# A change to a kernel

A Trainium2 kernel in raw Bass. Each change is traced through the code before it is run; then its result is given, and at the end why.

## The inputs

From the reference program:

~~~python
D_MODEL = 1024
BATCH = 1
SEQ = 512
DEPTH = 2
HEAD_DIM = 64
RET_HEADS = 8
DIL_HEADS = 8
SB_HEADS = D_MODEL // HEAD_DIM
RET_WIDTH = RET_HEADS * HEAD_DIM
DIL_WIDTH = DIL_HEADS * HEAD_DIM
SB_WIDTH = SB_HEADS * HEAD_DIM
HYB_IN = 4 * RET_WIDTH + 3 * DIL_WIDTH
D_FF = 2816
BLOCK = 128
RET_CHUNK = 128
RET_ROPE_THETA = 10000.0
ROPE_THETA = 500000.0
ROPE_DIM = HEAD_DIM // 4
DILATED_PATTERNS = ((128, 1), (512, 4), (2048, 16))
NORM_EPS = 1e-6
GN_EPS = 1e-5
N_EVEN = (DEPTH + 1) // 2
N_ODD = DEPTH // 2
MIX_WIDTH = D_MODEL
POOL_WIDTH = D_MODEL // 2
POOL_WINDOWS = (2, 4, 8, 16)
POOL_GROUPS = len(POOL_WINDOWS)
POOL_GC = POOL_WIDTH // POOL_GROUPS
NSA_HEADS = (MIX_WIDTH - POOL_WIDTH) // HEAD_DIM
KV_GROUPS = 2
HEADS_PER_GROUP = NSA_HEADS // KV_GROUPS
N_BRANCH = 3
CMP_LEN = 32
CMP_STRIDE = 16
SEL_LEN = 64
SEL_TOPN = 16
WINDOW = 512
Q_BLOCK = 128
D_FF_2 = 4 * D_MODEL
ROPE_THETA_2 = 10000.0
EPS = 1e-6
NEG = -1e30
FORCED_SCORE = 1e4
def setup_inputs(seed=0):
    out = dict(first_inputs(seed))
    for name, value in second_inputs(seed + 1).items():
        if name != "x":
            out[name + "_2"] = value
    return out
def setup_inputs(seed=0):
    import zlib
    import numpy as np
    out = dict(_drawn_inputs(seed))
    spreads = {}
    factors = {'ffn1_norm': 3.903,
     'ffn2_norm': 5.185,
     'ret_gn': 6.666,
     'final_norm': 2.67,
     'b_mod_2': 2.736,
     'norm1_2': 6.794,
     'q_norm_2': 8.0,
     'k_norm_2': 8.0}
    for name, (base, spread) in spreads.items():
        noise = np.random.default_rng([zlib.crc32(name.encode()), seed]).standard_normal(out[name].shape)
        drawn = base * np.exp(spread * noise) if base else spread * noise
        out[name] = __import__('jax').numpy.asarray(drawn.astype(out[name].dtype))
    for name, factor in factors.items():
        out[name] = (out[name] * factor).astype(out[name].dtype)
    return out
~~~

## The kernel

This version passes the check below. Parts that the changes do not touch are left out, as marked.

~~~python
import numpy as np
import concourse.bass as bass
from concourse import mybir
from contextlib import ExitStack
ALIGN = 32
F32, F32R = mybir.dt.float32, mybir.dt.float32r
ALU = mybir.AluOpType
ACT = mybir.ActivationFunctionType
AX = mybir.AxisListType
T = 512
KT = 8
RING = 4
AHEAD = 3
# ... lines 14 to 16 left out
F1_0, HYB, F2_0, F1_1, STICK, F2_1, NSA_0, REL_0, NSA_1, REL_1 = range(10)
# ... lines 18 to 22 left out
    def up(self, key, by=1):
        self.count += by
        if not self.counted:
            assert key not in self.at, key
            self.at[key] = self.count
        assert self.at[key] == self.count
        return self.sem, by
# ... lines 30 to 34 left out
    def then_inc(self, sem, by):
        return self
# ... lines 37 to 39 left out
    def wait_ge(self, sem, value):
        if self.passed.get(sem, 0) < value:
            self.passed[sem] = value
            if self.eng is not None:
                self.eng.wait_ge(sem, value)
    def table(self, name):
        if self.table_set != name and self.eng is not None:
            self.eng.preload_act_table_set(name)
        self.table_set = name
# ... lines 49 to 52 left out
    def activation(self, o, a, f, **kw):
        return self.eng.activation(o, a, f, **kw) if self.eng is not None else Blank()
    def tensor_tensor(self, o, a, b, f):
        return self.eng.tensor_tensor(o, a, b, f) if self.eng is not None else Blank()
    def scalar_tensor_tensor(self, o, a, s, b, f, g):
        return self.eng.scalar_tensor_tensor(o, a, s, b, f, g) if self.eng is not None else Blank()
    def tensor_scalar(self, o, a, s, t, f, g=None):
        if self.eng is None:
            return Blank()
        return self.eng.tensor_scalar(o, a, s, t, f) if g is None else self.eng.tensor_scalar(o, a, s, t, f, g)
# ... lines 63 to 70 left out
    def tensor_tensor_scan(self, *a):
        return self.eng.tensor_tensor_scan(*a) if self.eng is not None else Blank()
    def tensor_copy(self, o, a):
        return self.eng.tensor_copy(o, a) if self.eng is not None else Blank()
    def memset(self, o, v):
        return self.eng.memset(o, v) if self.eng is not None else Blank()
# ... lines 77 to 83 left out
    def add(self, ap, size, pooled=False):
        self.src.append((ap, size))
        if pooled:
            self.pooled.add(len(self.src) - 1)
        return len(self.src) - 1
def plan_ffn(stream, win, wout):
    steps, folds = [], [(c, k) for c in range(6) for k in range(9)]
    def fold(n):
        for _ in range(n):
# ... lines 93 to 123 left out
    before = gate_up(0, None)
    before = gate_up(1, before)
    down(0, before)
    before = gate_up(2, None)
# ... lines 128 to 135 left out
    def unit():
        at[0] += 1
        return stream.add(w[at[0] - 1], 1024)
    steps = []
# ... lines 140 to 169 left out
    def out(half, d):
        k = (4, 0)[half] * 128
        return ("out", half, d, stream.add(wo[d, :, k:k + 512], 512))
# ... lines 173 to 181 left out
def plan_stick(stream, w, wo):
    at = [0]
    def unit():
        at[0] += 1
        return stream.add(w[at[0] - 1], 1024, True)
    steps = []
# ... lines 188 to 191 left out
    for j in range(4):
        steps.append(("v", 1, j, unit()))
        if j == 0:
            steps.append(("v evac", 0))
# ... lines 196 to 245 stand in the diff
    return steps
def plan_nsa(stream, w, wo):
    at = [0]
    def unit():
        at[0] += 1
        return stream.add(w[at[0] - 1], 1024)
    def out(d, k, n):
        return ("out", d, k, n, stream.add(wo[d, :, k * 128:(k + n) * 128], n * 128))
    steps = [("kv", j, unit()) for j in range(4)]
# ... lines 255 to 302 left out
    steps = []
    def up(p, before):
        t0 = 0
        if p == 0:
            units = [stream.add(w1[t], 1024) for t in range(4)]
            steps.append(("first", units))
            steps.extend([("evac", 0, 0), ("evac", 0, 1), ("evac", 0, 2)])
            t0, before = 4, (0, 3)
        for t in range(t0, 8):
            steps.append(("up", p, t, stream.add(w1[8 * p + t], 1024)))
            if before:
                steps.append(("evac",) + before)
            before = (p, t)
        return before
# ... lines 317 to 325 left out
    before = up(0, None)
    before = up(1, before)
    down(0, before)
    before = up(2, None)
    down(1, before)
    before = up(3, None)
# ... lines 332 to 334 left out
def two_block_kernel(nc, ins, out):
    with ExitStack() as ctx:
# ... lines 337 to 352 left out
        ps = ctx.enter_context(nc.psum_tensor("ps", [128, 8, T], F32))
# ... lines 354 to 360 left out
        rstd = sb("rstd", [128, T])
# ... lines 362 to 367 left out
        one = sb("one", [128, 2])
# ... lines 369 to 380 left out
        tmp = sb("tmp", [128, slots, T], offset=slots_at)
# ... lines 382 to 384 left out
        def B(b):
            return ps[:, b, :]
        def S(i):
            return tmp[:, i, :]
        def Sr(i):
            return tmpr[:, i, :]
        def region(main, small_):
            return main.rearrange("p s c -> p (s c)"), small_
        def block_of(reg, hd, j):
            if j == 2:
                return reg[1][:, 256 * hd:256 * hd + 256]
            c = 1024 * hd + (0, 512, None, 896)[j]
            return reg[0][:, c:c + T - 128 * j]
        PSCOL = (0, 0, 0, 384)
        stream = Stream()
        steps = {
            F1_0: plan_ffn(stream, ins["f1i"][0], ins["f1o"][0]),
            HYB: plan_hyb(stream, ins["hyb"], ins["hybo"]),
            F2_0: plan_ffn(stream, ins["f2i"][0], ins["f2o"][0]),
            F1_1: plan_ffn(stream, ins["f1i"][1], ins["f1o"][1]),
            STICK: plan_stick(stream, ins["sb"], ins["sbo"]),
# ... lines 406 to 413 left out
        def signal(name):
            every.append(Signal(ctx.enter_context(nc.semaphore(name))))
            return every[-1]
# ... lines 417 to 425 left out
        unit = signal("pe_unit")
# ... lines 427 to 431 left out
        rstd_up, rstd_t_up = signal("dve_rstd"), signal("dve_rstd_t")
        a_hi, a_lo = signal("act_a_hi"), signal("dve_a_lo")
# ... lines 434 to 441 left out
        score, low, ex, den, soft = (signal("pe_score"), signal("dve_low"), signal("act_ex"), signal("dve_den"),
                                     signal("dve_soft"))
        soft_pool = signal("pool_soft")
        turn, tee_a, tee_v, val = signal("pe_turn"), signal("act_tee"), signal("dve_tee"), signal("pe_val")
        rz, r_val, r_sq, r_var, r_rs, r_y, r_fin = (signal("dve_rz"), signal("pe_rval"), signal("act_r_sq"),
                                                    signal("pe_r_var"), signal("act_r_rs"), signal("dve_r_y"),
                                                    signal("dve_r_fin"))
# ... lines 449 to 456 stand in the diff
        n_sq, n_var, n_rs, n_new, n_nrm, n_sn, n_rot = (signal("act_n_sq"), signal("dve_n_var"), signal("act_n_rs"),
                                                        signal("dve_n_new"), signal("dve_n_nrm"), signal("dve_n_sn"),
# ... lines 459 to 472 left out
        def lo_of(u):
            return w_lo_pool[u] if u in stream.pooled else w_lo[u]
# ... lines 475 to 481 stand in the diff
               STICK: region(tmp[:, 45:49, :], S(49)),
               NSA_0: region(tmp[:, 24:28, :], S(28))}
        TEE[NSA_1] = TEE[NSA_0]
        DIL_BIAS, NSA_BIAS = S(47), S(35)
        DEC = (S(48), S(49))
        GROUPS = ((3,), (2, 0), (1,))
        def q_slots(i):
            return 33 + 4 * (i % 2), 32 + 4 * (i % 2)
        def k_slots(i):
# ... lines 491 to 533 left out
        def last_add(s, d, half=1):
            p = {F1_0: 2, HYB: 1, F2_0: 2, F1_1: 2, STICK: 1, F2_1: 2, NSA_0: 6, REL_0: 3, NSA_1: 6}[s - 1]
            return (s - 1, p, d) if half or finish_halves(s, d) == WHOLE else (s - 1, p, d, "half")
        unit_at, bank_of = {}, {}
        def look_up():
            for s in steps:
                n = -1
                for step in steps[s]:
                    kind = step[0]
                    if kind == "first":
                        for m, u in enumerate(step[1:] if s in FFN else step[1]):
                            n += 1
                            bank_of[u] = n
                            unit_at[s, ("gate", "up")[m] if s in FFN else "up", 0, 0 if s in FFN else m] = u
                    elif kind in ("gate", "up", "down") and len(step) == 4:
                        n += 1
                        bank_of[step[3]] = n % (6 if s in FFN else 8)
                        unit_at[(s,) + step[:3]] = step[3]
                    elif kind == "gate":
                        bank_of[step[2]] = step[1] % 2
                        unit_at[s, "gate", step[1]] = step[2]
                    elif kind == "v":
                        unit_at[s, "v", step[1]] = step[3]
# ... lines 557 to 564 stand in the diff
                        unit_at[(s,) + step[:2]] = step[2]
                    elif kind == "out" and s in (HYB, STICK):
                        n += 1
                        _, half, d, u = step
                        unit_at[s, "out", half, d] = u
# ... lines 570 to 586 stand in the diff
            return small[:, n, 0:16] if what == "kv" else small[:, 9 + n, 0:2]
        def pe_program(pe):
            free = {b: [] for b in range(8)}
            def claim(b):
                for sig, key in free[b]:
                    pe.wait_ge(*sig[key])
                free[b] = []
            def h_of(s):
                return lambda k: (hh[:, k, :], hl[:, k, :], h_hi, (s, k), h_lo, (s, k))
# ... lines 596 to 598 left out
            def product(b, u, mov, ks, start, stop, at=0):
                c = u % RING
                for n, k in enumerate(ks):
                    mh, ml, sig_h, key_h, sig_l, key_l = mov(k)
                    w = slice((k - at) * 128, (k - at + 1) * 128)
                    pe.wait_ge(*w_hi[u])
                    pe.wait_ge(*sig_h[key_h])
                    pe.matmul(B(b), wh[:, c, w], mh, start=start and n == 0, stop=False)
                    pe.wait_ge(*lo_of(u))
                    pe.matmul(B(b), wl[:, c, w], mh, start=False, stop=False)
                    pe.wait_ge(*sig_l[key_l])
                    m = pe.matmul(B(b), wh[:, c, w], ml, start=False, stop=stop and n == len(ks) - 1)
                return m
# ... lines 612 to 649 left out
            def triangle_turn(s, i, z, hd, kts, b, sig, c0=0):
                for kt in kts:
                    c = c0 + PSCOL[kt]
                    for t in range(kt, 4):
                        src = block_of(z, hd, 3 - t)[:, kt * 128:(kt + 1) * 128]
                        m = pe.transpose(ps[:, b, c + (t - kt) * 128:c + (t - kt + 1) * 128], src, ident[:, :])
                return m
            def values(o, tees, v, start, stop):
                for kt in range(4):
                    for hd in range(2):
                        m = pe.matmul(ps[64 * hd:64 * hd + 64, o, kt * 128:T], v(kt, hd), block_of(tees, hd, kt),
                                      start=start and kt == 0, stop=stop and kt == 3)
                return m
# ... lines 663 to 704 left out
            def hyb(s):
                for step in steps[s]:
# ... lines 707 to 721 left out
                    elif kind == "score":
# ... lines 723 to 738 left out
                        else:
                            for g, js in enumerate(((0,), (1, 3), (2,))):
                                bs = ((2, 3), (4, 5), (2, 3))[g]
# ... lines 742 to 750 left out
                    elif kind == "turn":
# ... lines 752 to 763 left out
                        triangle_turn(s, i, Z[s][0], 1, (2,), 0, turn, 256).then_inc(*turn.up((s, i, 4)))
                        free[0] = [(tee_a, (s, i, 4))]
                    elif kind == "val":
                        i = step[1]
                        pe.wait_ge(*tee_a[s, i, 4])
                        pe.wait_ge(*v_up[s, 0, 3])
                        claim(6)
                        values(6, TEE[s], lambda kt, hd: vd[:, kt, (2 * i + hd) * 64:(2 * i + hd) * 64 + 64],
                               True, True).then_inc(*val.up((s, i)))
# ... lines 773 to 789 left out
                    elif kind == "gate":
# ... lines 791 to 793 left out
                        product(b, u, h_of(s), range(KT), True, True).then_inc(*unit.up(u))
                        free[b] = [(g_up, n)]
                    elif kind == "out":
                        _, half, d, u = step
                        out_proj(s, u, d, range(4 - 4 * half, 8 - 4 * half), half)
            def stick(s):
                for step in steps[s]:
                    kind = step[0]
                    if kind == "v":
                        _, half, j, u = step
                        bks = [4 * half + t for t in range(4)]
                        tokens(s, j, u, bks)
                        if j == 3:
                            for t in range(4):
# ... lines 808 to 826 stand in the diff
                        pe.wait_ge(*qk_lo_pool[s, i, 0])
# ... lines 828 to 834 stand in the diff
                            c = PSCOL[3 - t]
                            pair_product([ps[:, b, c:c + n] for b in bs], q, slice(t * 128, n), k, slice(0, n), t != 0, False,
                                         skip_group_check=True)
                        for t in group:
                            c = PSCOL[3 - t] + t * 128
                            for hd in range(2):
                                m = pe.matmul(ps[:, bs[hd], c:c + 128], masks[:, 1, :], masks[:, 0, :], start=False,
# ... lines 842 to 873 stand in the diff
            def norm_halves(s):
                pe.wait_ge(*filled["ones"])
# ... lines 876 to 898 left out
            def nsa(s):
                l = (s - NSA_0) // 2
                norm_halves(s)
                for step in steps[s]:
# ... lines 903 to 910 left out
                    elif kind == "gates":
                        u = step[1]
                        claim(0)
                        product(0, u, h_of(s), range(KT), True, True).then_inc(*unit.up(u))
# ... lines 915 to 1064 left out
            def rel(s):
                norm_halves(s)
                for step in steps[s]:
                    kind = step[0]
                    if kind == "first":
# ... lines 1070 to 1084 left out
                        for t, (b, u) in enumerate(four):
                            product(b, u, h_of(s), range(KT - 2, KT), False, True).then_inc(*unit.up(u))
                            free[b] = [(sq_up, (s, 0, t))]
                    elif kind == "up":
# ... lines 1089 to 1091 left out
                        product(b, u, h_of(s), range(KT), True, True).then_inc(*unit.up(u))
                        free[b] = [(sq_up, (s, p, t))]
                    elif kind == "down":
# ... lines 1095 to 1097 left out
                        product(b, u, a_of(s, p), range(KT), True, True).then_inc(*unit.up(u))
# ... lines 1099 to 1103 left out
            stick(STICK)
            ffn(F2_1)
            nsa(NSA_0)
            rel(REL_0)
            nsa(NSA_1)
# ... lines 1109 to 1114 stand in the diff
                n = stream.src[u][1]
                act.wait_ge(*raw_in[u % RING][u])
                if u >= RING:
                    act.wait_ge(*unit[u - RING])
                act.activation(wh[:, u % RING, 0:n], raw[:, u % RING, 0:n], ACT.Copy).then_inc(*w_hi.up(u))
            def norm_tile(s, d):
# ... lines 1121 to 1124 left out
                act.activation(hh[:, d, :], x[:, d, :], ACT.Copy, scale=gains[:, gain_of[s], d:d + 1]).then_inc(*h_hi.up((s, d)))
# ... lines 1126 to 1128 left out
            def sum_tile(s, d):
# ... lines 1130 to 1135 left out
                if s == NSA_0:
                    if 3 <= d < 6:
                        act.wait_ge(*ssum2_up[d - 3])
                    for n, c in enumerate(finish_halves(s, d)):
                        act.activation(S(square2_slot(d))[:, c], x[:, d, c], ACT.Square,
                                       scale=gains[:, 6, d:d + 1]).then_inc(*square2.up((s, d, n)))
# ... lines 1142 to 1148 left out
            def norm(s, b, b_t=None):
# ... lines 1150 to 1152 left out
                act.activation(S(41), B(b), ACT.Sqrt, bias=eps[:, 0:1]).then_inc(*root.up((s, 0)))
                if b_t is not None:
                    act.wait_ge(*msq_t[s])
                    act.activation(rstd_t[:, :], ps[:, b_t, 0:8], ACT.Sqrt, bias=eps[:, 0:1]).then_inc(*root_t.up(s))
            def norm_halves(s):
                act.table(EXP)
                if s == NSA_0:
                    for n, c in enumerate(HALVES):
                        act.wait_ge(*h_fine["var", n])
                        act.activation(S(32)[:, c], S(32)[:, c], ACT.Ln).then_inc(*root.up((s, n)))
# ... lines 1163 to 1173 left out
            def modulated(s):
                l, half = (s - NSA_0) // 2, (s - NSA_0) % 2
                act.wait_ge(*mod_done[2 * l + half, 1])
                for d in range(KT):
                    parts = HALVES if d == 0 else WHOLE
                    for n, c in enumerate(parts):
                        act.wait_ge(*h_scaled[s, d, n])
                        i = act.activation(hh[:, d, c], S(scaled_slots(d)[0])[:, c], ACT.Identity,
                                           scale=mod[:, l, 3 * half + 1, d:d + 1], bias=mod[:, l, 3 * half, d:d + 1])
# ... lines 1183 to 1190 left out
            def mix(s, slot, b, ready):
                act.wait_ge(*ready)
                act.activation(a0h[:, slot, :], B(b), ACT.Copy).then_inc(*a_hi.up((s, 0, slot)))
# ... lines 1194 to 1213 left out
            def hyb(s):
                for step in steps[s]:
# ... lines 1216 to 1220 left out
                    elif kind == "v evac":
                        half = step[1]
                        act.wait_ge(*rstd_t_up[s])
                        act.wait_ge(*unit[unit_at[s, "v", half]])
                        for t in range(4):
                            act.activation((vd, vr)[half][:, t, :], B(4 * half + t), ACT.Copy,
                                           scale=rstd_t[:, 2 * t:2 * t + 1]).then_inc(*v_up.up((s, half, t)))
# ... lines 1228 to 1258 left out
                    elif kind == "rval":
                        i = step[1]
                        if i == 4:
                            act.wait_ge(*val[s, 3])
                        act.wait_ge(*r_val[i])
                        act.activation(r_y_of(i), B(6 + i % 2), ACT.Square).then_inc(*r_sq.up(i))
                    elif kind == "var":
# ... lines 1266 to 1268 left out
                        act.activation(r_y_of(i), B(4), ACT.Ln, bias=eps[:, 1:2]).then_inc(*r_rs.up((i, 0)))
                        act.wait_ge(*r_rs[i, 0])
                        act.activation(r_y_of(i), r_y_of(i), ACT.Exp, scale=-0.5).then_inc(*r_rs.up((i, 1)))
# ... lines 1272 to 1278 left out
                    elif kind == "fin":
                        i = step[1]
                        act.wait_ge(*r_fin[i])
                        act.activation(a0h[:, i - 4, :], r_y_of(i), ACT.Copy).then_inc(*a_hi.up((s, 0, i - 4)))
# ... lines 1283 to 1286 left out
            def stick(s):
                for step in steps[s]:
# ... lines 1289 to 1293 left out
                    elif kind == "v evac":
                        half = step[1]
                        act.wait_ge(*rstd_t_up[s])
                        act.wait_ge(*unit[unit_at[s, "v", half]])
# ... lines 1298 to 1336 stand in the diff
                        tile(s + 1, step[2])
            def nsa(s):
                norm_halves(s)
                modulated(s)
                act.table(EXP)
                for step in steps[s]:
# ... lines 1343 to 1345 left out
                    elif kind in ("kv norm", "q norm"):
                        what = kind[:-5]
                        act.wait_ge(*unit[unit_at[s, "v", int(what == "q")]])
                        n, b0, o = (256, 0, 0) if what == "kv" else (512, 4, 4)
                        for t in range(4):
# ... lines 1351 to 1354 left out
                            if what == "kv":
                                act.activation(vsw[:, t, :], ps[:, t, 256:512], ACT.Copy).then_inc(*v_up.up((s, 0, t)))
                        norm_root(s, what)
                    elif kind == "turn kv":
# ... lines 1359 to 1361 left out
                        act.activation(kTh[:, :, t * 128:(t + 1) * 128], ps[:, b, 0:256].rearrange("p (n t) -> p n t", t=128),
                                       ACT.Copy).then_inc(*kt_hi.up((s, t)))
                    elif kind == "gates":
                        weights(step[1] + AHEAD)
                        act.wait_ge(*unit[step[1]])
                        act.activation(gate_row_s[0:32, :], ps[0:32, 0, :], ACT.Copy).then_inc(*gate_row.up(s))
                    elif kind == "gate turn":
                        act.wait_ge(*gate_t_mm[s])
                        act.activation(gate_s[:, :].rearrange("p (t c) -> p t c", c=24),
                                       ps[:, 3, 0:128].rearrange("p (t c) -> p t c", c=32)[:, :, 0:24], ACT.Exp,
                                       scale=-1.0).then_inc(*gate_ex.up(s))
                    elif kind == "window":
                        weights(step[2] + AHEAD)
                    elif kind == "copies":
                        kv = step[1]
                        b = (0, 3)[kv]
                        act.wait_ge(*unit[unit_at[s, "window", kv]])
# ... lines 1379 to 1387 left out
                    elif kind == "squeeze":
# ... lines 1389 to 1391 left out
                        act.activation(tmp[ROWS[kv], SIL, 256:320], ps[ROWS[kv], (1, 3)[kv], 0:64], ACT.Exp,
                                       scale=-1.0).then_inc(*sig_ex.up((s, kv)))
# ... lines 1394 to 1517 left out
        def dve_program(dve):
            def weights(u):
                if u >= units or u in stream.pooled:
                    return
                n = stream.src[u][1]
                c = u % RING
                dve.wait_ge(*w_hi[u])
                if u >= RING:
                    dve.wait_ge(*unit[u - RING])
                dve.tensor_tensor(wl[:, c, 0:n], raw[:, c, 0:n], f32(wh[:, c, 0:n]), ALU.subtract).then_inc(*w_lo.up(u))
# ... lines 1528 to 1533 left out
            def add(s, p, d, u, scale, last):
                b = bank_of[u]
                dve.wait_ge(*unit[u])
                if last and d == KT - 1 and s + 1 >= NSA_0:
                    for n, c in enumerate(HALVES):
                        dve.scalar_tensor_tensor(x[:, d, c], ps[:, b, c], scale, x[:, d, c], ALU.mult, ALU.add).then_inc(
                            *x_add.up((s, p, d) if n else (s, p, d, "half")))
                else:
                    dve.scalar_tensor_tensor(x[:, d, :], B(b), scale, x[:, d, :], ALU.mult, ALU.add).then_inc(*x_add.up((s, p, d)))
                if last:
                    norm_lo(s + 1, d)
# ... lines 1545 to 1614 left out
            def mix_lo(s, slot, src):
                dve.wait_ge(*a_hi[s, 0, slot])
                dve.tensor_tensor(a0l[:, slot, :], src, f32(a0h[:, slot, :]), ALU.subtract).then_inc(*a_lo.up((s, 0, slot)))
# ... lines 1618 to 1628 left out
            def hyb(s):
                shuf_r = [(i + 16) % 32 for i in range(32)]
                shuf_d = [(i + 8) % 16 if i < 16 else i for i in range(32)]
                for step in steps[s]:
# ... lines 1633 to 1686 left out
                    elif kind == "score":
# ... lines 1688 to 1694 left out
                        for g, js in enumerate(((0,), (1, 3), (2,))):
                            bs = ((2, 3), (4, 5), (2, 3))[g]
                            dve.wait_ge(*score[s, i, g])
# ... lines 1698 to 1706 left out
                    elif kind == "gate":
# ... lines 1708 to 1710 left out
                        dve.tensor_tensor(sg[:, n, :], B(n % 2), rstd[:, :], ALU.mult).then_inc(*g_up.up(n))
                    elif kind == "fin":
# ... lines 1713 to 1718 left out
                        mix_lo(s, i - 4, r_y_of(i))
                    elif kind == "out":
                        weights(step[3] + AHEAD)
# ... lines 1722 to 1727 stand in the diff
                for step in steps[s]:
                    kind = step[0]
                    if kind == "v":
                        weights(step[3] + AHEAD)
# ... lines 1732 to 1790 stand in the diff
                        _, half, d = step
                        add(s, half, d, unit_at[s, "out", half, d], 1.0, half == 1)
# ... lines 1793 to 1801 left out
            def modulated(s):
                l, half = (s - NSA_0) // 2, (s - NSA_0) % 2
                for d in range(KT):
# ... lines 1805 to 1819 left out
                    dve.tensor_tensor(hl[:, d, :], S(j), f32(hh[:, d, :]), ALU.subtract).then_inc(*h_lo.up((s, d)))
# ... lines 1821 to 2085 left out
        def pool_program(pool):
            def weights(u):
                if u not in stream.pooled:
                    return
                n, c = stream.src[u][1], u % RING
                pool.wait_ge(*w_hi[u])
                pool.wait_ge(*unit[u - RING])
                pool.tensor_tensor(wl[:, c, 0:n], raw[:, c, 0:n], f32(wh[:, c, 0:n]), ALU.subtract).then_inc(*w_lo_pool.up(u))
# ... lines 2094 to 2142 left out
            def hyb(s):
                for step in steps[s]:
                    kind = step[0]
                    if kind == "norm":
                        pool.wait_ge(*tab_in["rope"]["rope"])
                        pool.wait_ge(*rstd_up[s, 0])
                        for i in (2, 3, 0, 1):
                            pool.tensor_tensor(tabs[:, i, :], tabs[:, i, :], rstd[:, :], ALU.mult).then_inc(*tabs_up.up(i))
# ... lines 2151 to 2159 left out
                        tile(s + 1, step[2])
            def stick(s):
                for step in steps[s]:
# ... lines 2163 to 2169 stand in the diff
                        hi, lo = (q_slots, k_slots)[w](i)
                        pool.wait_ge(*qk_hi[s, i, w])
                        pool.tensor_tensor(Sr(lo), S(lo), f32(Sr(hi)), ALU.subtract).then_inc(*qk_lo_pool.up((s, i, w)))
# ... lines 2173 to 2270 left out
        def sp_program(sp):
            def weights(u):
                if u >= units:
                    return
                src, n = stream.src[u]
                if u >= RING:
                    sp.wait_ge(*lo_of(u - RING))
                sp.dma_start(raw[:, u % RING, 0:n], src).then_inc(*raw_in[u % RING].up(u, 16))
            def mod_load(f, n):
# ... lines 2280 to 2282 left out
                sp.dma_start(S(43 + n % 3), ins["w_mod"][l, k * 128:(k + 1) * 128, c * T:(c + 1) * T]).then_inc(
                    *mod_in[n % 3].up((f, n), 16))
            def table(name, dst, src, key):
                sp.dma_start(dst, src).then_inc(*tab_in[name].up(key, 16))
# ... lines 2287 to 2323 left out
            def stick(s):
                for step in steps[s]:
                    kind = step[0]
                    if kind == "v":
                        weights(step[3] + LEAD)
# ... lines 2329 to 2335 stand in the diff
            def nsa(s):
                l = (s - NSA_0) // 2
# ... lines 2338 to 2340 left out
                table("rope2", S(38), ins["rope2"], s)
                table("gain", tmp[:, 39, 0:256], ins["qk_gain"][l], s)
                table("nsm", nsm[:, 0:292], ins["nsa_small"][l], s)
                table("w1", tmp[:, 24:28, :], ins["cmp_w1"][l].rearrange("p a j e -> p (a j e)").rearrange("p (s c) -> p s c", c=T), s)
# ... lines 2345 to 2485 left out
    for kind, p in HYB_UNITS:
# ... lines 2487 to 2504 left out
        kc, ks, kw, vc, vs, vw = [kv[:, i * 128:(i + 1) * 128] for i in range(6)]
# ... lines 2506 to 2543 left out
~~~

## The check

Each version is built for the chip and then run in the instruction-level simulator with its race detector on. The run must end, and the outputs must be finite and agree with the reference within bounds. A version can fail by a data race, a semaphore race, a deadlock, NaN or inf, wrong values, a read of memory that it has not written, or a refusal by the build. The simulator fills memory that was never written with NaN and refuses most reads of bytes that still belong to an earlier tile.

## Change 1, to the kernel above

~~~diff
--- before.py
+++ after.py
@@ -196,50 +196,30 @@
     def out(half, d):
         k = half * 512
         return ("out", half, d, stream.add(wo[d, :, k:k + 512], 512))
-    for i in range(11):
-        dense = i < 8
-        if dense:
-            steps.append(("q", i, unit()))
-        elif i == 8:
-            steps.append(out(0, 0))
-        elif i == 9:
-            steps += [out(0, 3), out(0, 4), ("add", 0, 3)]
+    for i in range(10):
+        steps += [("q", i, unit())] if i < 8 else [out(0, 4 * i - 32), out(0, 4 * i - 31), ("add", 0, 4 * i - 32)]
         if i == 0:
             steps.append(("v evac", 1))
-        if i >= 3:
-            steps.append(("val", i - 3))
+        if i >= 2:
+            steps.append(("turn", i - 2))
+        if i < 8:
+            steps.append(("split", i, 0))
+        else:
+            steps.append(("add", 0, 4 * i - 31))
         if 1 <= i <= 8:
-            steps.append(("ch", i - 1, 0))
-        if 2 <= i <= 9:
-            steps.append(("turn", i - 2, 0))
-        if dense:
-            steps.append(("split", i, 0))
-            u = unit()
-            steps.append(("ka", i, u))
-        elif i == 8:
-            steps += [("add", 0, 0), out(0, 1)]
-        elif i == 9:
-            steps += [out(0, 5), ("add", 0, 4), out(0, 6), ("add", 0, 5)]
+            steps += [("ch", i - 1, g) for g in range(3)]
+        if i < 8:
+            steps.append(("k", i, unit()))
         if 1 <= i <= 8:
-            steps.append(("sub", i - 1, 0))
-            steps.append(("ch", i - 1, 1))
-        if dense:
-            steps.append(("kb", i, u))
-        elif i == 8:
-            steps += [("add", 0, 1), out(0, 2)]
-        if 2 <= i <= 9:
-            steps.append(("turn", i - 2, 1))
-        if 1 <= i <= 8:
-            steps.append(("sub", i - 1, 1))
-            steps.append(("ch", i - 1, 2))
-        if dense:
-            steps.append(("split", i, 1))
-        elif i == 8:
-            steps.append(("add", 0, 2))
-        elif i == 9:
-            steps += [out(0, 7), ("add", 0, 6), ("add", 0, 7)]
-        if 1 <= i <= 8:
-            steps.append(("sub", i - 1, 2))
+            steps += [("sub", i - 1, g) for g in range(3)]
+        if i >= 8:
+            steps += [out(0, 4 * i - 30), out(0, 4 * i - 29)]
+        if i < 8:
+            steps += [("k evac", i), ("split", i, 1)]
+        if i >= 2:
+            steps.append(("val", i - 2))
+        if i >= 8:
+            steps += [("add", 0, 4 * i - 30), ("add", 0, 4 * i - 29)]
     for d in range(KT):
         steps += [out(1, d)] + ([("add", 1, d - 1)] if d else [])
     steps.append(("add", 1, 7))
@@ -449,8 +429,8 @@
         g_up, g_silu = signal("dve_g"), signal("act_g_silu")
         mask_up = signal("dve_mask")
         qk_up = signal("dve_qk")
-        s_cap, s_ln, s_suf, s_sub, s_ex = (signal("dve_s_cap"), signal("act_s_ln"), signal("dve_s_suf"),
-                                           signal("dve_s_sub"), signal("act_s_ex"))
+        s_stay, s_left, s_take, s_zero = (signal("act_s_stay"), signal("dve_s_left"), signal("dve_s_take"),
+                                          signal("dve_s_zero"))
         half_msq2, h_scaled, h_fine, root2, k_up = (signal("pe_msq2"), signal("dve_h_scaled"), signal("dve_h_fine"),
                                                     signal("act_root2"), signal("act_k"))
         mean_v = signal("dve_mean")
@@ -475,7 +455,7 @@
         vr, vd, sg, tabs = (tmp[:, 4 * i:4 * i + 4, :] for i in range(4, 8))
         vs = tmp[:, 16:24, :].rearrange("p (t a) d -> p t (a d)", a=2)
         Z = {HYB: [region(tmp[:, 42:46, :], S(46))] * 2,
-             STICK: [region(tmp[:, 40:44, :], S(44)), region(tmp[:, 27:31, :], S(31))],
+             STICK: [region(tmp[:, 40:44, :], S(44))],
              NSA_0: [region(tmp[:, 38:42, :], S(42)), region(tmp[:, 43:47, :], S(47))]}
         Z[NSA_1] = Z[NSA_0]
         TEE = {HYB: region(mix_tmp[:, 0:4, :], mix_tmp[:, 8, :]),
@@ -557,8 +537,8 @@
                     elif kind == "rope":
                         unit_at[s, "rope", step[1], step[2]] = step[3]
                         bank_of[step[3]] = step[2]
-                    elif s == STICK and kind in ("q", "kb"):
-                        unit_at[s, "qk", step[1], int(kind == "kb")] = step[2]
+                    elif s == STICK and kind in ("q", "k"):
+                        unit_at[s, "qk", step[1], int(kind == "k")] = step[2]
                     elif kind in ("kv", "q"):
                         unit_at[s, "v", int(kind == "q")] = step[2]
                     elif kind in ("window", "pooled"):
@@ -570,17 +550,17 @@
                         if s == HYB:
                             bank_of[u] = (0, 1, 2, 3, 5)[n % 5]
                         else:
-                            bank_of[u] = 0 if n < 4 else (2, 3, 4, 5, 0)[n % 5]
+                            bank_of[u] = (0, 7, 0, 1, 0, 7, 0, 2)[d] if half == 0 else (3, 4, 5, 0, 1, 2)[d % 6]
                     elif kind == "out":
                         n += 1
                         _, d, k, _, u = step
                         unit_at[s, "out", k, d] = u
                         bank_of[u] = (0, 7)[n % 2] if k < 6 else (0, 2, 3, 4, 5)[n % 5]
         look_up()
-        def group_of(reg, hd, g):
-            if g == 2:
-                return reg[1][:, 256 * hd:256 * hd + 256]
-            return reg[0][:, 1024 * hd + 512 * g:1024 * hd + 512 * g + 512]
+        STICK_BANKS = ((6, 7), (2, 3), (4, 5))
+        def left_of(hd, g, t):
+            c = PSCOL[3 - t]
+            return tmp[:, 25 + 2 * (g % 2) + hd, c:c + (t + 1) * 128]
         def small_at(what, n):
             if what == "q":
                 return small[:, 3 + 2 * n:5 + 2 * n, :].rearrange("p a c -> p (a c)")
@@ -808,19 +788,12 @@
                                 free[bks[t]] = [(v_up, (s, half, t))]
                     elif kind == "norm":
                         norm(s, 6, 7)
-                    elif kind == "q":
+                    elif kind in ("q", "k"):
                         _, i, u = step
-                        claim(0)
-                        product(0, u, h_of(s), range(KT), True, True).then_inc(*unit.up(u))
-                        free[0] = [(qk_up, (i, 0))]
-                    elif kind == "ka":
-                        _, i, u = step
-                        claim(0)
-                        product(0, u, h_of(s), range(KT // 2), True, False)
-                    elif kind == "kb":
-                        _, i, u = step
-                        product(0, u, h_of(s), range(KT // 2, KT), False, True).then_inc(*unit.up(u))
-                        free[0] = [(qk_up, (i, 1))]
+                        b = int(kind == "k")
+                        claim(b)
+                        product(b, u, h_of(s), range(KT), True, True).then_inc(*unit.up(u))
+                        free[b] = [(qk_up, (i, b))]
                     elif kind == "ch":
                         _, i, g = step
                         group = GROUPS[g]
@@ -828,7 +801,7 @@
                         pe.wait_ge(*qk_lo_pool[s, i, 1])
                         pe.wait_ge(*mask_up[0])
                         q, k = ([Sr(n) for n in slots_of(i)] for slots_of in (q_slots, k_slots))
-                        bs = ((2, 3), (4, 5))[(3 * i + g) % 2]
+                        bs = STICK_BANKS[g]
                         claim(bs[0]), claim(bs[1])
                         for t in group:
                             n = (t + 1) * 128
@@ -842,32 +815,31 @@
                                               stop=t == group[-1], skip_group_check=True)
                         m.then_inc(*score.up((s, i, g)))
                         for hd in range(2):
-                            free[bs[hd]] = [(s_sub, (i, g, hd))]
+                            free[bs[hd]] = [(s_stay, (i, g, hd))]
                     elif kind == "turn":
-                        _, i, hd = step
+                        i = step[1]
                         pe.wait_ge(*consts["ident"]["ident"])
-                        pe.wait_ge(*s_ex[i, 2, hd])
-                        z = Z[s][i % 2]
-                        if hd == 1:
-                            claim(1)
-                            triangle_turn(s, i, z, 0, (2,), 1, turn)
-                            triangle_turn(s, i, z, 1, (2,), 1, turn, 256).then_inc(*turn.up((s, i, 4)))
-                            free[1] = [(tee_a, (s, i, 4))]
-                        claim(6)
-                        triangle_turn(s, i, z, hd, (0,), 6, turn).then_inc(*turn.up((s, i, 2 * hd)))
-                        free[6] = [(tee_v, (s, i, 2 * hd))]
-                        claim(7)
-                        triangle_turn(s, i, z, hd, (1, 3), 7, turn).then_inc(*turn.up((s, i, 2 * hd + 1)))
-                        free[7] = [(tee_a, (s, i, 2 * hd + 1))]
+                        pe.wait_ge(*s_take[i, 2, 1])
+                        z, n = Z[s][0], 0
+                        for hd in range(2):
+                            for kts, b in (((0,), 2 + 2 * hd), ((1, 3), 3 + 2 * hd)):
+                                claim(b)
+                                triangle_turn(s, i, z, hd, kts, b, turn).then_inc(*turn.up((s, i, n)))
+                                free[b] = [(tee_v if n in (1, 3) else tee_a, (s, i, n))]
+                                n += 1
+                        claim(1)
+                        triangle_turn(s, i, z, 0, (2,), 1, turn)
+                        triangle_turn(s, i, z, 1, (2,), 1, turn, 256).then_inc(*turn.up((s, i, 4)))
+                        free[1] = [(tee_a, (s, i, 4))]
                     elif kind == "val":
                         i = step[1]
-                        pe.wait_ge(*tee_a[s, i, 3])
-                        pe.wait_ge(*tee_v[s, i, 2])
+                        pe.wait_ge(*tee_a[s, i, 4])
+                        pe.wait_ge(*tee_v[s, i, 3])
                         pe.wait_ge(*v_up[s, 1, 3])
-                        claim(1)
-                        values(1, TEE[s], lambda kt, hd: vs[:, kt, (2 * i + hd) * 64:(2 * i + hd) * 64 + 64],
+                        claim(6)
+                        values(6, TEE[s], lambda kt, hd: vs[:, kt, (2 * i + hd) * 64:(2 * i + hd) * 64 + 64],
                                True, True).then_inc(*val.up((s, i)))
-                        free[1] = [(a_lo, (s, 0, i))]
+                        free[6] = [(a_lo, (s, 0, i))]
                     elif kind == "out":
                         _, half, d, u = step
                         out_proj(s, u, d, range(4 * half, 4 * half + 4), half)
@@ -1109,6 +1081,7 @@
             rel(REL_1)
         def act_program(act):
             SILU, SQRT, EXP = "silu_and_others", "sqrt_and_others", "natural_log_exp_and_others"
+            SIGMOID = "sigmoid_and_others"
             def weights(u):
                 if u >= units:
                     return
@@ -1298,39 +1271,31 @@
                         for t in range(4):
                             act.activation(vs[:, t, half * T:(half + 1) * T], B(4 * half + t), ACT.Copy,
                                            scale=rstd_t[:, 2 * t:2 * t + 1]).then_inc(*v_up.up((s, half, t)))
-                    elif kind in ("q", "kb"):
+                    elif kind in ("q", "k"):
                         weights(step[2] + AHEAD)
                     elif kind == "split":
                         _, i, w = step
                         qk_split(s, i, w, qk_up[i, w])
                     elif kind == "ch":
                         _, i, g = step
-                        act.table(EXP)
+                        act.table(SIGMOID)
                         w = (512, 512, 256)[g]
+                        act.wait_ge(*score[s, i, g])
                         for hd in range(2):
-                            l = tmp[:, 25 + hd, 0:w]
-                            act.wait_ge(*s_cap[i, g, hd])
-                            act.activation(l, l, ACT.Exp).then_inc(*s_ln.up((i, g, hd, 0)))
-                            act.wait_ge(*s_ln[i, g, hd, 0])
-                            act.activation(l, l, ACT.Ln, bias=1.0).then_inc(*s_ln.up((i, g, hd, 1)))
-                    elif kind == "sub":
-                        _, i, g = step
-                        for hd in range(2):
-                            z = group_of(Z[s][i % 2], hd, g)
-                            act.wait_ge(*s_sub[i, g, hd])
-                            act.activation(z, z, ACT.Exp).then_inc(*s_ex.up((i, g, hd)))
+                            if g == 2 or i:
+                                act.wait_ge(*s_take[(i, 0, hd) if g == 2 else (i - 1, 1, hd) if g else (i - 1, 2, hd)])
+                            act.activation(tmp[:, 25 + 2 * (g % 2) + hd, 0:w], ps[:, STICK_BANKS[g][hd], 0:w], ACT.Sigmoid,
+                                           scale=-1.0).then_inc(*s_stay.up((i, g, hd)))
                     elif kind == "turn":
-                        _, i, hd = step
-                        if hd == 0 and i:
+                        i = step[1]
+                        if i:
                             act.wait_ge(*val[s, i - 1])
-                        if hd == 1:
-                            act.wait_ge(*turn[s, i, 4])
-                            act.activation(TEE[s][1], B(1), ACT.Copy).then_inc(*tee_a.up((s, i, 4)))
-                        act.wait_ge(*turn[s, i, 2 * hd + 1])
-                        act.activation(TEE[s][0][:, 1024 * hd + 512:1024 * hd + 1024], B(7),
-                                       ACT.Copy).then_inc(*tee_a.up((s, i, 2 * hd + 1)))
+                        for n in (0, 2, 4):
+                            act.wait_ge(*turn[s, i, n])
+                            o = TEE[s][0][:, 512 * n:512 * n + 512] if n < 4 else TEE[s][1]
+                            act.activation(o, B((2, 3, 4, 5, 1)[n]), ACT.Copy).then_inc(*tee_a.up((s, i, n)))
                     elif kind == "val":
-                        mix(s, step[1], 1, val[s, step[1]])
+                        mix(s, step[1], 6, val[s, step[1]])
                     elif kind == "out":
                         weights(step[3] + AHEAD)
                     elif kind == "add" and step[1] == 1:
@@ -1722,6 +1687,19 @@
                     elif kind == "add":
                         _, half, d = step
                         add(s, half, d, unit_at[s, "out", half, d], 1.0, half == 1)
+            def qk_evac(i, w):
+                u = unit_at[STICK, "qk", i, w]
+                o = (q_slots, k_slots)[w](i)[1]
+                if i >= 2:
+                    dve.wait_ge(*score[STICK, i - 2, 2])
+                dve.wait_ge(*mask_up[0])
+                dve.wait_ge(*rstd_up[STICK, 0])
+                dve.wait_ge(*unit[u])
+                if w == 0:
+                    m = dve.scalar_tensor_tensor(S(o), B(0), 0.125, rstd[:, :], ALU.mult, ALU.mult)
+                else:
+                    m = dve.tensor_tensor(S(o), B(1), rstd[:, :], ALU.mult)
+                m.then_inc(*qk_up.up((i, w)))
             def stick(s):
                 dve.wait_ge(*tab_in["sbmask"]["sbmask"])
                 dve.tensor_copy(masks[:, :, :].rearrange("p a b -> p (a b)"), tmp[:, 32, 0:256]).then_inc(*mask_up.up(0))
@@ -1732,59 +1710,47 @@
                     elif kind == "norm":
                         norm(s)
                         norm_t(s)
-                    elif kind in ("q", "kb"):
-                        _, i, u = step
-                        w = int(kind == "kb")
-                        weights(u + AHEAD)
-                        o = (q_slots, k_slots)[w](i)[1]
-                        if i >= 2:
-                            dve.wait_ge(*score[s, i - 2, 2])
-                        if i == w == 0:
-                            dve.wait_ge(*mask_up[0])
                         dve.wait_ge(*rstd_up[s, 0])
-                        dve.wait_ge(*unit[u])
-                        if w == 0:
-                            m = dve.scalar_tensor_tensor(S(o), B(0), 0.125, rstd[:, :], ALU.mult, ALU.mult)
-                        else:
-                            m = dve.tensor_tensor(S(o), B(0), rstd[:, :], ALU.mult)
-                        m.then_inc(*qk_up.up((i, w)))
-                    elif kind == "ch":
-                        _, i, g = step
-                        w = (512, 512, 256)[g]
-                        bs = ((2, 3), (4, 5))[(3 * i + g) % 2]
-                        dve.wait_ge(*score[s, i, g])
                         for hd in range(2):
-                            dve.tensor_scalar(tmp[:, 25 + hd, 0:w], ps[:, bs[hd], 0:w], 30.0, None,
-                                              ALU.min).then_inc(*s_cap.up((i, g, hd)))
+                            for j in range(4):
+                                n = T - 128 * j
+                                m = dve.memset(block_of(Z[s][0], hd, j)[:, n - 1:n], 0.0)
+                        m.then_inc(*s_zero.up(0))
+                    elif kind == "q":
+                        weights(step[2] + AHEAD)
+                        qk_evac(step[1], 0)
+                    elif kind == "k":
+                        weights(step[2] + AHEAD)
+                    elif kind == "k evac":
+                        qk_evac(step[1], 1)
                     elif kind == "sub":
                         _, i, g = step
-                        w = (512, 512, 256)[g]
-                        bs = ((2, 3), (4, 5))[(3 * i + g) % 2]
-                        if g == 0 and i >= 2:
-                            dve.wait_ge(*turn[s, i - 2, 3])
+                        if g == 0 and i:
+                            dve.wait_ge(*turn[s, i - 1, 4])
                         for hd in range(2):
-                            reg = Z[s][i % 2]
-                            z, zb = group_of(reg, hd, g), ps[:, bs[hd], 0:w]
-                            dve.wait_ge(*s_ln[i, g, hd, 1])
-                            dve.tensor_tensor(z, zb, tmp[:, 25 + hd, 0:w], ALU.max).then_inc(
-                                *s_suf.up((i, g, hd, "top")))
-                            dve.wait_ge(*s_suf[i, g, hd, "top"])
+                            dve.wait_ge(*s_stay[i, g, hd])
+                            for t in GROUPS[g]:
+                                o = left_of(hd, g, t)[:, ::-1]
+                                m = dve.tensor_tensor_scan(o, o, one[:, 0:1].to_broadcast([128, (t + 1) * 128]), 1.0, ALU.mult,
+                                                           ALU.mult)
+                            m.then_inc(*s_left.up((i, g, hd)))
+                            dve.wait_ge(*s_left[i, g, hd])
                             for t in GROUPS[g]:
                                 n = (t + 1) * 128
-                                o = block_of(reg, hd, 3 - t)[:, ::-1]
-                                m = dve.tensor_tensor_scan(o, one[:, 0:1].to_broadcast([128, n]), o, 0.0, ALU.mult, ALU.add)
-                            m.then_inc(*s_suf.up((i, g, hd)))
-                            dve.wait_ge(*s_suf[i, g, hd])
-                            dve.tensor_tensor(z, zb, z, ALU.subtract).then_inc(*s_sub.up((i, g, hd)))
+                                left = left_of(hd, g, t)
+                                m = dve.tensor_tensor(block_of(Z[s][0], hd, 3 - t)[:, 0:n - 1], left[:, 1:n], left[:, 0:n - 1],
+                                                      ALU.subtract)
+                            m.then_inc(*s_take.up((i, g, hd)))
                     elif kind == "turn":
-                        _, i, hd = step
-                        if hd == 0 and i:
+                        i = step[1]
+                        if i:
                             dve.wait_ge(*val[s, i - 1])
-                        dve.wait_ge(*turn[s, i, 2 * hd])
-                        dve.tensor_scalar(TEE[s][0][:, 1024 * hd:1024 * hd + 512], B(6), 1.0, None,
-                                          ALU.mult).then_inc(*tee_v.up((s, i, 2 * hd)))
+                        for n in (1, 3):
+                            dve.wait_ge(*turn[s, i, n])
+                            dve.tensor_scalar(TEE[s][0][:, 512 * n:512 * n + 512], B((2, 3, 4, 5)[n]), 1.0, None,
+                                              ALU.mult).then_inc(*tee_v.up((s, i, n)))
                     elif kind == "val":
-                        mix_lo(s, step[1], B(1))
+                        mix_lo(s, step[1], B(6))
                     elif kind == "out":
                         weights(step[3] + AHEAD)
                     elif kind == "add":
@@ -2163,7 +2129,7 @@
                     kind = step[0]
                     if kind == "v":
                         weights(step[3] + AHEAD)
-                    elif kind in ("q", "kb"):
+                    elif kind in ("q", "k"):
                         weights(step[2] + AHEAD)
                     elif kind == "split":
                         _, i, w = step
@@ -2329,7 +2295,7 @@
                     elif kind == "norm":
                         sp.wait_ge(*msq[s, 0])
                         table("sbmask", tmp[:, 32, 0:256], ins["sbmask"], "sbmask")
-                    elif kind in ("q", "kb"):
+                    elif kind in ("q", "k"):
                         weights(step[2] + LEAD)
                     elif kind == "out":
                         weights(step[3] + LEAD)
~~~

### Trace

1. Hunks in order.
 - `plan_stick`: ten rounds replace eleven. In a round the order is q, turn(i-2), split 0, ch(i-1, 0..2), k, sub(i-1, 0..2), k evac, split 1, val(i-2). `ka`/`kb` become one `k`, and the half-0 outs move.
 - Signals: `s_cap, s_ln, s_suf, s_sub, s_ex` become `s_stay, s_left, s_take, s_zero`.
 - `Z[STICK]` shrinks to one region, slots 40-43 and 44.
 - `look_up`: key `kb` becomes `k`; out banks change. `group_of` gives way to `STICK_BANKS` and `left_of` (slots 25-28).
 - PE: q in bank 0, k in bank 1, scores in 6/7, 2/3, 4/5, turns in 2-5 and 1, values in 6.
 - ACT: sigmoid of the negated score into slots 25-28; three tee copies.
 - DVE: `qk_evac`, memset of the last columns of Z, product scan, difference, two tee copies.
 - Pool and SP: `kb` becomes `k`.

2. Arithmetic. ACT writes stay = sigmoid(-s). The scan `(o, o, one..., 1.0, mult, mult)` runs on the reversed view, so left[j] is the product of stay over keys j and later. `left[:, 1:n] - left[:, 0:n - 1]` is then (1 - stay[j]) times the product over later keys. The old code computed exp(s - suffix sum of softplus), which is the same quantity. Column n-1 is set to 0 by the memset, which is right if the mask is strict on the diagonal; the contents of `sbmask` are left out. A masked score gives stay = 1 and take = 0. The formula holds for the rest.

3. Shapes. `left_of` for g=0 is t=3, c=0, 512 columns. For g=1 it is t=2 at 0..384 and t=0 at 384..512. For g=2 it is t=1 at 0..256. These match the score columns `PSCOL[3 - t]`, and ACT fills w = 512, 512, 256, so each scan reads bytes just written. The memset covers both heads and j = 0..3, at n-1 = 511, 383, 255, 127. Together with the n-1 difference columns, every Z column is written.

4. Does the memset hit a live slot? Slot 41 is inside Z and ACT `norm` writes `S(41)`. The memset at j=1 and j=3 of head 0 touches slot 41. `dve.wait_ge(*rstd_up[s, 0])` stands before it, so the norm has read the slot first if rstd is made from it, as the name suggests. The DVE body of `norm` and the users of `mod_load` slots 43-45 are left out, so earlier readers of slots 43 and 44 cannot be settled from print.

5. PSUM handover. Scores free their banks on `s_stay`, the only remaining reader. Turn n=0..3 claims banks 2, 3, 4, 5 and frees them on tee_a, tee_v, tee_a, tee_v, matching ACT `for n in (0, 2, 4)` and DVE `for n in (1, 3)`. Bank 1 alternates between k (freed by `qk_up (i, 1)`) and turn 4 (freed by `tee_a (s, i, 4)`). Bank 6 alternates between score g=0 and val (freed by `a_lo`). PE val waits for tee_a 4 and tee_v 3, each last on its queue. Banks close.

6. Reuse of Z and slots. DVE sub(i, 0) waits `turn[s, i - 1, 4]`, PE's last transpose of that head pair, before overwriting Z. ACT guards slots 25/26 for g=2 with `s_take[(i, 0, hd)]`, for g=0 with `s_take[(i - 1, 2, hd)]`, and 27/28 with `s_take[(i - 1, 1, hd)]`. The data hazards close. The g=2 guard, however, makes ACT wait inside ch(i-1, 2) for DVE work that the plan lists later, in sub(i-1, 0).

7. Does that wait close into a cycle? ACT and DVE both walk `steps[s]` in order, and each blocks at a `wait_ge`. Round 1: ACT finishes ch(0,0) and ch(0,1), then at ch(0,2) waits `s_take[(0,0,0)]`. DVE must pass q1, `qk_evac(1,0)`, and the `k` step before sub(0,0). `qk_evac(1,0)` needs only PE q1, whose weights were split ahead. In the `k` step DVE calls `weights(step[2] + AHEAD)`; for STICK's v, q and k units it returns at once because of `u in stream.pooled`. sub(0,0) needs `s_stay[0,0,hd]`, already issued. Round 1 proceeds.

8. Which later calls are not pooled? Count from q0 = unit 0: q_i is 2i, k_i is 2i+1, and `out(0, 0)` is 16. `unit()` passes `True`; `out` calls `stream.add(wo[d, :, k:k + 512], 512)` without it. With AHEAD = 3:
 - k5 = 11 asks for 14 (q7), pooled.
 - q6 = 12 asks for 15 (k7), pooled.
 - k6 = 13 asks for 16, which is out(0,0) and not pooled.

9. Round 6 on DVE. At `("q", 6)` weights returns and qk_evac(6,0) runs. Then turn(4). Then `elif kind == "k": weights(step[2] + AHEAD)` reaches unit 16 and executes `dve.wait_ge(*w_hi[u])`. Only afterwards come sub(5,0), sub(5,1), sub(5,2).

10. Round 6 on ACT. q6 handles weights of unit 15, then turn(4), split(6,0), ch(5,0), ch(5,1). In ch(5,2) it executes the wait on `s_take[(5, 0, 0)]`. `w_hi` of unit 16 is incremented only in ACT's own `weights(16)`, called at `kind in ("q", "k")` for k6, after ch(5,2).

11. Cycle: ACT at ch(5,2) needs `s_take[5,0,0]` from DVE sub(5,0). DVE stands before that at the k6 step, needing `w_hi` of unit 16, which ACT issues after ch(5,2).

12. Can either wait be already met? `w_hi` counts one per unit in ACT order, and `Signal.up` asserts a key only once, so unit 16 cannot have been issued by an earlier call. `passed` skips a wait only if the same engine already waited for that value or more; neither engine has. `s_take` has its first increment of round i=5 in sub(5,0) alone. The Trainium skill's architecture overview says each engine has its own instruction stream and synchronizes only through semaphores, and its PSUM page gives ACT and DVE strict FIFO queues, so nothing later can pass a blocked wait.

13. Does another engine break the cycle? Pool's weights returns for unit 16, and PE produces neither `w_hi` nor `s_take`. SP can load raw unit 16, but that does not raise `w_hi`. The old plan had ACT's step waits on DVE placed without this g=2 guard across the k weights step.

14. Remaining places. Out banks for half 0 are (0, 7, 0, 1, 0, 7, 0, 2), with adds between reuses of bank 0 in the plan; these lie after round 6. `s_zero` is raised and nothing printed waits on it; harmless, since DVE take follows the memset on the same queue. Sigmoid takes its input from PSUM and writes SBUF, legal for ScalarE. Scan and tensor_tensor operands are all SBUF; no VectorE instruction gains two PSUM inputs.

15. Weighing. The mask convention and the slots 43/44 history remain unsettled but only possible. The cycle of steps 9-12 is fixed by program order and occurs on every schedule, in round 6 of the stick stage. The forecast is a run that stops there with ACT and DVE waiting on each other.

Verdict before the run: it deadlocks (chance of passing: 4 in 100).

### Result

The version deadlocked.

~~~text
DeadlockException: Deadlock detected!
simulate(): machine quiescent with 11 timeline(s) still parked — deadlock:
  Core 0: ACT waits for DVE, DVE waits for ACT.
  Core 0: ACT is stuck at I-24730 (Activation, kernel.py:54): dve_s_take (Sem203) is 30 and must be >= 31. DVE I-20597 (TensorTensor, kernel.py:56) would add 1, but comes 3 instructions after I-20592, where DVE is stuck; 17 more instructions would add to it.
  Core 0: DVE is stuck at I-20592 (TensorTensor, kernel.py:56): act_w_hi (Sem144) is 272 and must be >= 273. ACT I-24735 (Activation, kernel.py:54) would add 1, but comes 3 instructions after I-24730, where ACT is stuck; 289 more instructions would add to it.
  Core 0: PL is stuck at I-27296 (TensorTensor, kernel.py:56): act_qk_hi (Sem177) is 29 and must be >= 30. ACT I-24737 (Activation, kernel.py:54) would add 1, but comes 4 instructions after I-24730, where ACT is stuck; 10 more instructions would add to it.
  Core 0: PE is stuck at I-9701 (EventSemaphore, just before kernel.py:52): dve_s_
~~~

## Trying a fix

Step 11 names this cycle: ACT's `dve_s_take` at 30 of 31 is ch(5, 2), DVE's `act_w_hi` at 272 of 273 is unit 16 in k6. Unit 18 repeats it in k7. DVE's `weights` belongs after `sub`; moving it keeps the slot guard.

~~~diff
--- before.py
+++ after.py
@@ -1720,7 +1720,6 @@
                         weights(step[2] + AHEAD)
                         qk_evac(step[1], 0)
-                    elif kind == "k":
-                        weights(step[2] + AHEAD)
                     elif kind == "k evac":
+                        weights(unit_at[s, "qk", step[1], 1] + AHEAD)
                         qk_evac(step[1], 1)
                     elif kind == "sub":
~~~

DVE now reaches sub(5, 0) without unit 16, so ACT passes ch(5, 2) and issues `w_hi` in k6 before DVE asks at k evac. Unit 18 follows likewise, and each low part still precedes its out product in DVE order. Rounds 8 and 9 place their out weights before `ch` or after `sub` on both engines. Values, the mask convention and the end of the stage were not reached by the first run and remain the risk. Chance of passing: 83 in 100.

The patched version passed the check.

The pass confirms that round 6 completes and that the check finds no second fault in rounds 7 to 9; the patched version was not run on a chip. It is a cure: the needed split still waits on `w_hi`, and the sigmoid, product scan and slot guard all stay. It gives up starting the low parts of units 16 and 18 on DVE before `sub`. ACT could instead issue their high parts before `ch`, which no run tested.

## Why change 1 failed

An in-order engine cannot pass an unmet wait, so two engines that walk one plan must not each wait for something that the other issues after its own blocked step. The rule follows from the code and the message.

Before the change, every DVE step on which ACT waited inside `ch` stood no later in the plan than that `ch`: the wait was on `s_cap`, which DVE raised at the same step. A weights call after it could not close a cycle.

A chip would hang too (not run).

The trace in hindsight. Steps 9 to 11 decided it, and the message confirms both ends.

Three false steps. Step 5: "Bank 1 alternates between k" and turn 4; `out(0, 3)` takes bank 1 too, and so does `out(1, 4)`. The pass bears out the finding that the banks close. Step 7: "`qk_evac(1,0)` needs only PE q1"; it also waits on `mask_up[0]` and `rstd_up[STICK, 0]`. DVE raises the first before the plan begins, and the second belongs to the norm, so the finding stands. Step 14: "Scan and tensor_tensor operands are all SBUF"; the k branch of `qk_evac` is a `dve.tensor_tensor` that reads `B(1)`, which is PSUM. It is that instruction's only PSUM input, so the step's conclusion stands.

Step 8 stopped at k6; k7 = 15 asks for unit 18 and has the same shape.

Steps 2 and 4 left the mask contents and slots 43 and 44 open because of left-out lines. The patched version keeps that code, so its pass settles them for the simulator, as it does the unawaited `s_zero` of step 14.

To carry over. When a wait is added in a stage of one engine for work that another engine's program places later in a shared plan, list every step between the two and follow each prefetch helper across the stage's last units, where the helper's owner changes.
